# A change to a kernel

A Trainium2 kernel in Tile. Each change is traced through the code before it is run; then its result is given, and at the end why.

## The reference

~~~python
import jax, jax.numpy as jnp
from jax import lax
import numpy as np
D_MODEL = 1024
BATCH = 1
SEQ = 1024
DEPTH = 1
HGRN_EXPAND = 128
HGRN_WIDTH = D_MODEL
HGRN_HEADS = HGRN_WIDTH // HGRN_EXPAND
HGRN_HEAD_V = HGRN_WIDTH // HGRN_HEADS
HGRN_CHUNK = 16
POOL_WINDOWS = (2, 4, 8, 16)
POOL_GROUPS = len(POOL_WINDOWS)
POOL_WIDTH = D_MODEL
POOL_GROUP_DIM = POOL_WIDTH // POOL_GROUPS
D_FF = 4 * D_MODEL
IN_COLS = 4 * HGRN_WIDTH + POOL_WIDTH + 2 * D_MODEL
DEEPNORM_ALPHA = (2.0 * DEPTH) ** 0.25
DEEPNORM_BETA = (8.0 * DEPTH) ** -0.25
LN_EPS = 1e-5
RMS_EPS = 1e-6
kernel_name = "hgrn2_multiscale_pool_gated_hybrid_deepnorm"
def layer_norm(x, g, b):
    xf = x.astype(jnp.float32)
    mu = jnp.mean(xf, axis=-1, keepdims=True)
    var = jnp.mean(jnp.square(xf - mu), axis=-1, keepdims=True)
    y = (xf - mu) * lax.rsqrt(var + LN_EPS)
    return (y * g.astype(jnp.float32) + b.astype(jnp.float32)).astype(x.dtype)
def hgrn2_chunked(q, k, v, log_f):
    B, S, H, dk = q.shape
    dv = v.shape[-1]
    n = S // HGRN_CHUNK
    def to_chunks(t):
        return t.reshape(B, n, HGRN_CHUNK, H, t.shape[-1]).transpose(1, 0, 3, 2, 4)
    q, k, v, log_f = to_chunks(q), to_chunks(k), to_chunks(v), to_chunks(log_f)
    G = jnp.cumsum(log_f, axis=3)
    G_last = G[:, :, :, -1:, :]
    q_dec = q * jnp.exp(G)
    k_inv = k * jnp.exp(-G)
    k_to_end = k * jnp.exp(G_last - G)
    causal = jnp.tril(jnp.ones((HGRN_CHUNK, HGRN_CHUNK), dtype=bool))
    scores = jnp.einsum('nbhtd,nbhsd->nbhts', q_dec, k_inv)
    scores = jnp.where(causal, scores, 0.0)
    o_intra = jnp.einsum('nbhts,nbhsv->nbhtv', scores, v)
    def step(state, xs):
        q_c, k_c, v_c, decay_c = xs
        o_inter = jnp.einsum('bhtd,bhdv->bhtv', q_c, state)
        new_state = jnp.swapaxes(decay_c, -1, -2) * state + jnp.einsum('bhsd,bhsv->bhdv', k_c, v_c)
        return new_state, o_inter
    state0 = jnp.zeros((B, H, dk, dv), jnp.float32)
    _, o_inter = lax.scan(step, state0, (q_dec, k_to_end, v, jnp.exp(G_last)))
    o = o_intra + o_inter
    return o.transpose(1, 0, 3, 2, 4).reshape(B, S, H, dv)
def causal_multiscale_pool(v):
    B, S, _ = v.shape
    vg = v.reshape(B, S, POOL_GROUPS, POOL_GROUP_DIM).astype(jnp.float32)
    csum = jnp.cumsum(vg, axis=1)
    pos = jnp.arange(S)
    outs = []
    for g, w in enumerate(POOL_WINDOWS):
        c = csum[:, :, g]
        lagged = jnp.pad(c, ((0, 0), (w, 0), (0, 0)))[:, :S]
        count = jnp.minimum(pos + 1, w).astype(jnp.float32)[:, None]
        outs.append((c - lagged) / count - vg[:, :, g])
    return jnp.stack(outs, axis=2).astype(v.dtype)
def hybrid_mixer(x, w_in, lower_bound, hgrn_norm_g, w_a, w_pool, pool_scale, w_out):
    B, S, _ = x.shape
    proj = x @ w_in
    hw = HGRN_WIDTH
    splits = [hw, 2 * hw, 3 * hw, 4 * hw, 4 * hw + POOL_WIDTH, 4 * hw + POOL_WIDTH + D_MODEL]
    q, f_pre, i_val, o_gate, pool_v, gate_a, gate_b = jnp.split(proj, splits, axis=-1)
    qf = jax.nn.silu(q.astype(jnp.float32)) * (HGRN_EXPAND ** -0.5)
    lb = lower_bound.astype(jnp.float32)
    f = lb + (1.0 - lb) * jax.nn.sigmoid(f_pre.astype(jnp.float32))
    k = 1.0 - f
    log_f = jnp.log(f)
    shp = (B, S, HGRN_HEADS, HGRN_EXPAND)
    o = hgrn2_chunked(qf.reshape(shp), k.reshape(shp),
                      i_val.astype(jnp.float32).reshape(B, S, HGRN_HEADS, HGRN_HEAD_V), log_f.reshape(shp))
    o = o * lax.rsqrt(jnp.mean(jnp.square(o), axis=-1, keepdims=True) + RMS_EPS)
    o = o.reshape(B, S, hw) * hgrn_norm_g.astype(jnp.float32) * jax.nn.sigmoid(o_gate.astype(jnp.float32))
    a = o.astype(x.dtype) @ w_a
    pooled = causal_multiscale_pool(pool_v)
    b = jnp.einsum('bsgc,gcd->bsgd', pooled, w_pool).reshape(B, S, POOL_WIDTH) * pool_scale
    merged = jax.nn.sigmoid(gate_a) * a + jax.nn.sigmoid(gate_b) * b
    return merged @ w_out
def sq_relu_mlp(x, w_up, w_down):
    return jnp.square(jax.nn.relu(x @ w_up)) @ w_down
def setup_inputs(seed: int = 0) -> dict:
    key = jax.random.key(seed)
    ks = jax.random.split(key, 15)
    f32 = jnp.float32
    nrm = lambda k, s: jax.random.normal(k, s, f32)
    return {
        "x": nrm(ks[0], (BATCH, SEQ, D_MODEL)),
        "w_in": nrm(ks[1], (DEPTH, D_MODEL, IN_COLS)) * D_MODEL ** -0.5,
        "lb_logits": nrm(ks[2], (DEPTH + 1, HGRN_WIDTH)) * 0.5,
        "hgrn_norm_g": 1.0 + 0.05 * nrm(ks[3], (DEPTH, HGRN_WIDTH)),
        "w_a": nrm(ks[4], (DEPTH, HGRN_WIDTH, D_MODEL)) * HGRN_WIDTH ** -0.5,
        "w_pool": nrm(ks[5], (DEPTH, POOL_GROUPS, POOL_GROUP_DIM, POOL_GROUP_DIM)) * POOL_GROUP_DIM ** -0.5,
        "pool_scale": 1.0 + 0.05 * nrm(ks[6], (DEPTH, POOL_WIDTH)),
        "w_out": nrm(ks[7], (DEPTH, D_MODEL, D_MODEL)) * (D_MODEL ** -0.5) * DEEPNORM_BETA,
        "ln1_g": 1.0 + 0.05 * nrm(ks[8], (DEPTH, D_MODEL)),
        "ln1_b": 0.02 * nrm(ks[9], (DEPTH, D_MODEL)),
        "w_up": nrm(ks[10], (DEPTH, D_MODEL, D_FF)) * D_MODEL ** -0.5,
        "w_down": nrm(ks[11], (DEPTH, D_FF, D_MODEL)) * (D_FF ** -0.5) * DEEPNORM_BETA,
        "ln2_g": 1.0 + 0.05 * nrm(ks[12], (DEPTH, D_MODEL)),
        "ln2_b": 0.02 * nrm(ks[13], (DEPTH, D_MODEL)),
    }
def reference(x, w_in, lb_logits, hgrn_norm_g, w_a, w_pool, pool_scale, w_out,
              ln1_g, ln1_b, w_up, w_down, ln2_g, ln2_b):
    lower_bounds = jnp.cumsum(jax.nn.softmax(lb_logits.astype(jnp.float32), axis=0), axis=0)
    for l in range(DEPTH):
        mix = hybrid_mixer(x, w_in[l], lower_bounds[l], hgrn_norm_g[l], w_a[l], w_pool[l],
                           pool_scale[l], w_out[l])
        x = layer_norm(DEEPNORM_ALPHA * x + mix, ln1_g[l], ln1_b[l])
        x = layer_norm(DEEPNORM_ALPHA * x + sq_relu_mlp(x, w_up[l], w_down[l]), ln2_g[l], ln2_b[l])
    return x
_drawn_inputs = setup_inputs
def setup_inputs(seed=0):
    import zlib
    import numpy as np
    out = dict(_drawn_inputs(seed))
    spreads = {}
    factors = {'lb_logits': 6.24, 'hgrn_norm_g': 8.0, 'pool_scale': 4.593, 'ln1_b': 2.727, 'ln2_b': 2.755}
    for name, (base, spread) in spreads.items():
        noise = np.random.default_rng([zlib.crc32(name.encode()), seed]).standard_normal(out[name].shape)
        drawn = base * np.exp(spread * noise) if base else spread * noise
        out[name] = __import__('jax').numpy.asarray(drawn.astype(out[name].dtype))
    for name, factor in factors.items():
        out[name] = (out[name] * factor).astype(out[name].dtype)
    return out
~~~

## The kernel

This version passes the check below. Parts that the changes do not touch are left out, as marked.

~~~python
import math
from contextlib import ExitStack, contextmanager, nullcontext
import concourse.bass as bass
import concourse.tile as tile
from concourse import mybir
from concourse.masks import make_identity
from concourse._compat import with_exitstack
F32 = mybir.dt.float32
F32R = mybir.dt.float32r
U32 = mybir.dt.uint32
AF = mybir.ActivationFunctionType
ALU = mybir.AluOpType
_TC = dict(schedule_with_timeline_sim=True)
P = 128
S = 1024
D = 1024
FF = 4096
KT = D // P
HEADS = 8
HALF = 512
CH = HALF // P
SUB = 16
NB = HALF // SUB
# ... lines 24 to 30 stand in the diff
IDLE_PRODUCTS = 12
WINDOWS = (2, 4, 8, 16)
ALPHA = 2.0 ** 0.25
LN_EPS = 1e-5
RMS_EPS = 1e-6
QSCALE = float(P) ** -0.5
PSUM = bass.MemoryType.PSUM
@with_exitstack
def tile_hybrid_block(
    ctx: ExitStack,
    tc: tile.TileContext,
# ... lines 42 to 56 left out
):
    nc = tc.nc
    V, A, G, PE = nc.vector, nc.scalar, nc.gpsimd, nc.tensor
# ... lines 60 to 63 left out
    const = ctx.enter_context(tc.tile_pool(name="const", bufs=1))
# ... lines 65 to 67 left out
    pad = ctx.enter_context(tc.tile_pool(name="pad", bufs=1, side="right"))
    G.memset(pad.tile([P, 24], F32, name="pad_top"), 0.0)
# ... lines 70 to 72 left out
    def nm(s):
        seq[0] += 1
        return f"{s}_{seq[0]}"
    def act_tile():
        return act.tile([P, 2, HALF], F32R, tag="act", name=nm("act"))
    hg_tags = ["hg", "sc"]
    def ps_tile(tag="pj", bufs=4):
        if tag == "hg":
            hg_tags.append(hg_tags.pop(0))
            tag, bufs = hg_tags[-1], 1
        return pp.tile([P, HALF], F32, tag=tag, name=nm("ps_" + tag), bufs=bufs)
    def f(t):
        return t.bitcast(F32)
    def mm3(ps, terms):
        n = len(terms)
        for i, (wh, wl, xh, xl) in enumerate(terms):
            PE.matmul(ps, wh, xh, start=i == 0, stop=False)
            PE.matmul(ps, wh, xl, start=False, stop=False)
            PE.matmul(ps, wl, xh, start=False, stop=i == n - 1)
    def split_act(src):
        t = act_tile()
        hi, lo = t[:, 0], t[:, 1]
        A.copy(hi, src)
        V.tensor_sub(lo, src, f(hi))
        return hi, lo
    def split(src, tile_of):
        hi, lo = tile_of(), tile_of()
        A.copy(hi, src)
        V.tensor_sub(lo, src, f(hi))
        return hi, lo
    def split_into(t, src):
        hi = A.copy(t[:, 0], src)
        return V.tensor_sub(t[:, 1], src, f(t[:, 0])), hi
    ident = const.tile([P, P], F32, name="ident")
    make_identity(nc, ident)
    cmask = const.tile([P, P], F32, name="cmask")
    G.memset(cmask, 1.0)
    G.affine_select(
        out=cmask, in_=cmask, compare_op=ALU.is_ge, fill=0.0, base=0,
        pattern=[[1, P]], channel_multiplier=-1,
    )
    eps_rms = const.tile([P, 1], F32, name="eps_rms")
    G.memset(eps_rms, RMS_EPS)
    eps_ln = const.tile([P, 1], F32, name="eps_ln")
    G.memset(eps_ln, LN_EPS)
    inv_n = const.tile([P, HALO], F32, name="inv_n")
    for i in range(HALO):
        G.memset(inv_n[:, i : i + 1], 1.0 / (i + 1))
# ... lines 121 to 136 left out
    def first_tokens(name, *tags):
        for kp in range(CH):
            ps, _ = transposed(r[:CH], HALF if name == "a12" else 0, kp, tags[kp % len(tags)])
# ... lines 140 to 169 left out
    def w_blocks(src, c1, c2, tile_of=raw_tile):
        raw = tile_of(), tile_of()
        def load(*which):
            for kh in range(2):
                rows_of = src[kh * HALF : (kh + 1) * HALF, :].rearrange("(k p) c -> p k c", p=P)
                if c2 == c1 + P and len(which) == 2:
                    done = nc.sync.dma_start(
                        out=raw[kh].rearrange("p k n c -> p k (n c)"), in_=rows_of[:, :, c1 : c1 + 2 * P]
                    )
                else:
                    for n in which:
                        c = (c1, c2)[n]
                        done = nc.sync.dma_start(out=raw[kh][:, :, n], in_=rows_of[:, :, c : c + P])
            return done
        return raw, load
    def loaded_blocks(*args):
        raw, load = w_blocks(*args)
        load(0, 1)
        return raw
    def w_tile():
        return wq.tile([P, CH, P], F32R, tag="w", name=nm("w"), bufs=NW)
    def w_part(src):
        return split(src, w_tile)
    def w_diff(a, b):
        t = wq.tile([P, CH, P], F32, tag="t", name=nm("t"), bufs=2)
# ... lines 195 to 197 left out
    def c_wide(short=None):
        n_c[0] += short is None
        pool, n = (wq, 2) if (n_c[0] % 3 == 0 if short is None else short) else (ca, 4)
        return pool.tile([P, HALF + 2 * HALO], F32, tag="c", name=nm("c"), bufs=n)[:, : HALO + HALF]
    spare = []
    def c_tile(short=None):
        return spare.pop() if spare else c_wide(short)[:, HALO:]
    def c_soon():
        return c_tile(True)
    def c_late():
        return c_tile(False)
    def pair(raw, rooms, takes, pz_tag="pj", twin=False, pc_tag="pj"):
        b11, b12, b21, b22 = raw if len(raw) == 4 else (raw[kh][:, :, n] for kh in range(2) for n in range(2))
        c, ps = {}, {}
        def copied(room, ps):
            t = room()
            A.copy(t, ps)
# ... lines 215 to 234 left out
        def p1(w):
            ps["a"] = ps_tile()
            prod(ps["a"], w, "a11", True)
            c[11] = copied(rooms[0], ps["a"])
        def p2(w):
            ps["c"] = ps_tile(pc_tag, 4 if pc_tag == "pj" else 2)
            prod(ps["c"], w, "a12", True)
        def p7(w):
            ps["z"] = ps_tile(pz_tag, 4 if pz_tag == "pj" else 2)
            prod(ps["z"], w, "s3", True)
            with tc.high_priority(PRIO):
                takes[0](added(c[11], ps["c"]))
                c[22] = copied(rooms[2], ps["z"])
        def p6(w):
            prod(ps["a"], w, "s2", False)
            with tc.high_priority(PRIO):
# ... lines 251 to 253 left out
        def p4(w):
            prod(ps["z"], w, "a22", False)
            if not twin:
                with tc.high_priority(PRIO):
                    takes[2](added(c[21], ps["z"]))
        def p5(w):
            prod(ps["a"], w, "s1", False)
            with tc.high_priority(PRIO):
                takes[3](added(c[22], ps["a"]))
        def p3(w):
            prod(ps["a"], w, "s4", False)
            with tc.high_priority(PRIO):
# ... lines 266 to 268 left out
        def b_21():
            return w_part(b21)
        def b_22():
            return w_part(b22)
        return (
            ((t0,), ((t0, p1),)),
            ((b_21,), ((b_21, p2),)),
            *(
                (((t3,), ((t3, p7),)), ((t4,), ((t4, p4),)), ((t2,), ((t2, p6),)), ((t1,), ((t1, p5),)))
                if twin
                else (((t3, t2), ((t2, p6), (t3, p7))), ((t1, t4), ((t1, p5), (t4, p4))))
# ... lines 280 to 285 stand in the diff
            if made_now:
                made_now.pop(0)()
            with tc.issue_after(made_last[behind[i]]) if behind and behind[i] else nullcontext():
                ws = [{operand: operand() for operand in operands} for operands, _ in steps]
            for n in range(len(ws[0])):
                if made_now:
                    made_now.pop(0)()
# ... lines 293 to 298 stand in the diff
                with tc.issue_after(made_last[after]) if after else nullcontext():
                    second_tokens(name, tag)
            return made
        made = (
            (lambda: None, later("a22", "tr")), (later("s2", after="s3"),), (later("s1", after="s2"),),
            (later("s4", after="s1"),), (),
        )
        behind = (None, "s3", None, None, None)
        run(*(p[2 : 3] for p in pairs), made=made, behind=behind)
        run(third[:1])
        run(*(p[3 : 5] for p in pairs), made=made[1:], behind=behind[1:])
# ... lines 310 to 315 left out
    vd = [[dram(f"v{u}_{nh}", CH * HALF) for nh in range(2)] for u in range(2)]
    ca = ctx.enter_context(tc.tile_pool(name="ca", bufs=4, reuse_waits="tile"))
    wq = w_scope.enter_context(tc.tile_pool(name="wq", bufs=1, side="right", reuse_waits="tile"))
    with tc.tile_pool(name="xr", bufs=8, side="right", reuse_waits="tile") as xr:
# ... lines 320 to 324 left out
        ps = ps_tile("hg", 2)
        for _ in range(IDLE_PRODUCTS):
            PE.matmul(ps[:, P : 2 * P], ident, ident, start=True, stop=True)
        PE.transpose(ps[:, 0:32], prm_r, ident[0:32, 0:32])
        V.tensor_copy(prm, ps[:, 0:32])
        g_col, pscale = prm[:, 16:24], prm[:, 24:32]
# ... lines 331 to 336 left out
        A.activation(e01, e01, AF.Exp)
        V.tensor_add(lb, e01[:, 0:8], e01[:, 8:16])
        V.reciprocal(lb, lb)
        V.tensor_mul(lb, lb, e01[:, 0:8])
        V.tensor_scalar(one_lb, lb, -1.0, 1.0, ALU.mult, ALU.add)
# ... lines 342 to 351 left out
        def act_rows():
            return [f(act_tile()) for _ in range(2)]
        def wide_rows():
            return [xr.tile([P, CH, HALF], F32, tag="b", name=nm("b"), bufs=1)]
        def raw_tile_rows():
            return [raw_tile().rearrange("p k n c -> p (k n c)").rearrange("p (k c) -> p k c", c=HALF) for _ in range(2)]
# ... lines 358 to 366 left out
        for k0, k1 in ((0, 1), (1, 2), (2, 4)):
            load_x(0, slice(k0 * P, k1 * P))
            load_block(b11, 0, 0, (k0, k1))
        load_x(0, slice(HALF, D))
        load_block(b21, 1, 0)
        load_x(1, slice(0, HALF))
        load_block(b22, 1, 1)
        load_block(b12, 0, 1)
        load_x(1, slice(HALF, D))
# ... lines 376 to 378 left out
        def three(ps, w, name, k, c, first):
            t = slice(c * P, (c + 1) * P)
            th, tl = xp[name][k][:, 0, t], xp[name][k][:, 1, t]
            PE.matmul(ps, th, w[k][0], start=first, stop=False, skip_group_check=True)
            PE.matmul(ps, th, w[k][1], start=False, stop=False, skip_group_check=True)
            PE.matmul(ps, tl, w[k][0], start=False, stop=k == CH - 1, skip_group_check=True)
        chain = [ps_tile() for _ in range(CH)]
        def onto_chain(w, name, first, take):
            for k in range(CH):
                for c in range(CH):
                    three(chain[c], w, name, k, c, first and k == 0)
            with tc.high_priority(PRIO):
# ... lines 391 to 394 left out
                ps = ps_tile("hg", 2)
# ... lines 396 to 403 left out
        def copied(rooms, room):
            def take(c, ps):
                rooms[c] = room()
                A.copy(rooms[c], ps)
# ... lines 408 to 414 left out
        def take_p6(c, ps):
            made_last["p6"] = taken["s2", c] = V.tensor_add(c21[c], c21[c], ps).ins
# ... lines 417 to 420 left out
        def take_p3(c, ps):
            t = c_soon()
            A.copy(t, ps)
            put(0, 1, c, t)
        first_tokens("a11", "tr", "tr", "hg", "hg")
        w = parts(b11)
        first_tokens("a12", "tr")
# ... lines 428 to 430 left out
        second_tokens("s3", "tr")
# ... lines 432 to 436 left out
        second_tokens("a22", "tr")
        c22_rooms = iter(r[CH:])
        by_rows(w, "s3", copied(c22, lambda: next(c22_rooms)[:, :HALF]))
# ... lines 440 to 465 left out
    od = [[dram(f"o{h}_{u}") for u in range(2)] for h in range(HEADS)]
    ogd = [[dram(f"og{h}_{u}") for u in range(2)] for h in range(HEADS)]
    gad = [[dram(f"ga{j}_{u}") for u in range(2)] for j in range(8)]
    gbd = [[dram(f"gb{j}_{u}") for u in range(2)] for j in range(8)]
    pod = [[dram(f"po{j}_{u}") for u in range(2)] for j in range(8)]
    pbd = [[dram(f"pb{j}_{u}") for u in range(2)] for j in range(8)]
    osd = {name: [dram(f"{name}_{kp}") for kp in range(CH)] for name in ("s1", "s2", "s3", "s4")}
    merged = [[None] * KT for _ in range(2)]
# ... lines 474 to 478 left out
    def loaded(src, tile_of):
        t = tile_of()
        nc.sync.dma_start(out=t, in_=src)
        return t
    def o_operand(name):
        where = dict(a11=lambda kp: od[kp][0], a12=lambda kp: od[kp + CH][0], a22=lambda kp: od[kp + CH][1])
        for kp in range(CH):
            src = where[name](kp) if name in where else osd[name][kp]
            xp[name][kp] = act_tile()
            split_into(xp[name][kp], loaded(src, c_tile))
    def o_sums(kp, tile_of=c_tile):
        a11, a21, a12, a22 = (loaded(od[k][u], tile_of) for k, u in ((kp, 0), (kp, 1), (kp + CH, 0), (kp + CH, 1)))
        V.tensor_add(a22, a21, a22)
        V.tensor_sub(a21, a11, a21)
        V.tensor_sub(a11, a22, a11)
        V.tensor_sub(a12, a12, a11)
        for name, t in zip(("s3", "s2", "s1", "s4"), (a21, a11, a22, a12)):
            nc.sync.dma_start(out=osd[name][kp], in_=t)
    hg_scope = ExitStack()
    hgp = hg_scope.enter_context(tc.tile_pool(name="hgp", bufs=1, reuse_waits="tile"))
    mg_scope = ExitStack()
    with tc.tile_pool(name="tmp", bufs=1, side="right", reuse_waits="tile") as tmp:
# ... lines 501 to 513 stand in the diff
        def small(tag, shape, bufs=2):
            n = math.prod(shape[1:])
# ... lines 516 to 522 stand in the diff
            def take_f(u):
                def take(src):
                    t = fs[u] = fs[u] or tt("f")
                    A.activation(t, src, AF.Sigmoid)
                    A.activation(t, t, AF.Identity, bias=lb[:, h : h + 1], scale=one_lb[:, h : h + 1])
                return take
            def take_q(u):
                def take(src):
                    t = qs[u] = tt("q")
                    A.activation(t, src, AF.Sigmoid)
                    V.scalar_tensor_tensor(t, src, QSCALE, t, ALU.mult, ALU.mult)
                return take
            run(pair(
# ... lines 536 to 542 stand in the diff
        def output_gates(h):
            def take(dst, src=False):
                def put(t):
                    s = c_late() if src else t
                    A.activation(s, t, AF.Sigmoid)
                    nc.sync.dma_start(out=dst, in_=s)
                return put
            run(pair(
                loaded_blocks(w_in, 3 * D + h * P, 3 * D + (h + 1) * P), (c_soon, c_late, c_late),
                (take(ogd[h][0]), take(ogd[h + 1][0], True), take(ogd[h][1]), take(ogd[h + 1][1])),
            ))
        def gates(j):
            spare = j == KT - 1
            rooms = [lambda tag=tag: tt(tag) for tag in ("q", "f", "og")] if spare else (c_soon, c_late, c_late)
            def take(dst, src=None, more=None):
                def put(t):
                    s = (tt("v") if spare else c_late()) if src else t
                    more_of = loaded(more, lambda: tt("v")) if more is not None else None
                    A.activation(s, t, AF.Sigmoid)
                    if more_of is not None:
                        V.tensor_mul(s, s, more_of)
                    nc.sync.dma_start(out=dst if more is None else more, in_=s)
# ... lines 565 to 570 left out
        def pool_products(g):
            tags = iter(("q", "f", "og", "v") * 3)
            def room(dtype=F32):
                return tt(next(tags), dtype)
# ... lines 575 to 577 left out
            for u in range(2):
                pl = [split(loaded(pod[2 * g + i][u], room), row_tile) for i in range(2)]
                for i in range(2):
                    w = slice(i * P, (i + 1) * P)
                    j = 2 * g + i
                    t = room() if j == KT - 1 else loaded(gbd[j][u], room)
                    ps = ps_tile()
                    mm3(ps, [(wh[:, c, w], wl[:, c, w], *pl[c]) for c in range(2)])
                    if j == KT - 1:
                        A.activation(t, ps, AF.Copy, scale=pscale[:, j : j + 1])
                    else:
                        V.scalar_tensor_tensor(t, ps, pscale[:, j : j + 1], t, ALU.mult, ALU.mult)
                    nc.sync.dma_start(out=pbd[j][u], in_=t)
        def pooled(g):
            j, win = 2 * g, WINDOWS[g]
            def mean(c, u):
                for lo in (QUARTER, 0):
                    pv = c[:, lo : lo + HALO + QUARTER]
                    cur = pv
                    for lev in range(g + 1):
                        s = 1 << lev
                        nx = small("pA" if lev % 2 == 0 else "pC", [P, HALO + QUARTER + HALO], 1)[:, : HALO + QUARTER]
                        V.tensor_add(nx[:, 2 * s - 1 :], cur[:, 2 * s - 1 :], cur[:, s - 1 : HALO + QUARTER - s])
                        cur = nx
                    n = HALO
                    if u == 0 and lo == 0:
# ... lines 604 to 606 left out
                    V.scalar_tensor_tensor(pv[:, n:], cur[:, n:], 1.0 / win, pv[:, n:], ALU.mult, ALU.subtract)
# ... lines 608 to 610 left out
            before = small("bef", [P, HALO])
# ... lines 612 to 614 left out
            def first(c, i):
                G.memset(c[:, :HALO], 0.0)
# ... lines 617 to 621 left out
            def take_11(_):
                c = wide[0][0]
                A.copy(before, c[:, HALF:])
                first(c, 0)
            def take_21(_):
                c = wide[0][1]
                A.copy(c[:, :HALO], before)
                second(c, 0)
            def take_12(ps):
                c, c22 = c_wide(True), wide[1][1]
                A.copy(c[:, HALO:], ps)
                A.copy(c22[:, :HALO], c[:, HALF:])
                first(c, 1)
                second(c22, 1)
            run(pair(
                loaded_blocks(w_in, 4 * D + j * P, 4 * D + (j + 1) * P),
                (lambda: room(0, 0), lambda: room(0, 1), lambda: room(1, 1)), (take_11, take_12, take_21, lambda _: None),
            ))
        def blk(t):
            return t.rearrange("p (b s) -> p b s", s=SUB)
        def pairs_of(t):
            return t.rearrange("p (b e s) -> p b e s", e=2, s=SUB)
        def half64(t, e):
# ... lines 645 to 795 stand in the diff
        def mg_tile(tag, bufs):
            return lambda: (pk[0] if tag == "ga" else mg).tile([P, HALF], F32, tag=tag, name=nm(tag), bufs=bufs)
        pk, parked, wo = [], {}, []
        def out_row(raw, tile_of):
            hi, lo = tile_of()
            A.copy(hi, raw)
            V.tensor_sub(lo, raw, f(hi))
            wo.append((hi, lo))
        def parts_of(tile_of):
            def two():
                t = tile_of()
                return t[:, 0], t[:, 1]
            return two
        def gated(j, u, park):
            def take(src):
                t = loaded(gad[j][u], mg_tile("ga", 12))
                V.tensor_mul(t, t, src)
                V.tensor_add(t, t, loaded(pbd[j][u], mg_tile("gb", 2)))
# ... lines 814 to 818 left out
        def mg_raw():
            return mg.tile([P, CH, 2, P], F32, tag="raw", name=nm("raw"), bufs=3)
        def a_pair(p):
# ... lines 822 to 824 left out
            return pair(raw, (c_tile, room, room), takes, "hg", True)
# ... lines 826 to 828 left out
        def out_rows_of(*ks):
            for k in ks:
                out_row(loaded(w_out[k * P : (k + 1) * P, :HALF], mg_tile("gb", 2)), parts_of(act_tile))
# ... lines 832 to 840 left out
    with tc.tile_pool(name="pk", bufs=1, side="right", reuse_waits="tile") as parking:
# ... lines 842 to 849 left out
        for i, after in enumerate(then):
# ... lines 851 to 855 left out
    def stats(t, cc, st):
        V.bn_stats(st[:, cc], t[:, cc * HALF : (cc + 1) * HALF])
    def layer_norm(t, st, gamma, beta, fast=0):
        mv = stat.tile([P, 4], F32, tag="lmv", name=nm("lmv"), bufs=4)
        mean, rstd = mv[:, 0:1], mv[:, 2:3]
        V.bn_aggr(mv[:, 0:2], st)
        A.activation(rstd, mv[:, 1:2], AF.Sqrt, bias=eps_ln)
        if fast:
            parts = [slice(i, i + D // fast) for i in range(0, D, D // fast)]
            for w in parts:
                V.scalar_tensor_tensor(t[:, w], t[:, w], mean, gamma[:, w], ALU.subtract, ALU.mult)
            V.reciprocal(rstd, rstd)
            for w in parts:
                V.scalar_tensor_tensor(t[:, w], t[:, w], rstd, beta[:, w], ALU.mult, ALU.add)
            return
        V.reciprocal(rstd, rstd)
        V.tensor_scalar(mv[:, 3:4], mean, rstd, -1.0, ALU.mult, ALU.mult)
        A.activation(t, t, AF.Identity, bias=mv[:, 3:4], scale=rstd)
        V.tensor_mul(t, t, gamma)
        G.tensor_add(t, t, beta)
    def stat_tile():
        return stat.tile([P, 2, 6], F32, tag="lst", name=nm("lst"), bufs=8)
    def ln_params(tile_of, *srcs):
        out = []
        for src in srcs:
            out.append(tile_of())
            nc.scalar.dma_start(out=out[-1], in_=src.to_broadcast([P, D]))
        return out
    NP = FF // P // 2
    hid = [[hd.tile([P, HALF], F32, tag=f"h{i}_{s}", name=f"h{i}_{s}") for s in range(7)] for i in range(NP)]
    xd = [hd.tile([P, D], F32, tag=f"x{t}", name=f"x{t}") for t in range(8)]
    xt[0] = [c_tile() for _ in range(CH)]
    with tc.tile_pool(name="wo", bufs=1, side="right", reuse_waits="tile") as mp:
# ... lines 889 to 925 left out
    def down_rows(b, out):
        rows_of = w_down[b * M * 2 * P : (b + 1) * M * 2 * P, :].rearrange("(n s p) c -> s p n c", s=2, p=P)
        def load(s, n, behind):
            with tc.issue_after(behind.ins):
                nc.sync.dma_start(out=out[s][:, n : n + 2], in_=rows_of[s][:, n : n + 2])
        return [lambda behind, s=s, n=n: load(s, n, behind) for s in range(2) for n in range(0, M, 2)]
    with tc.tile_pool(name="up", bufs=1, side="right", reuse_waits="tile") as up:
# ... lines 933 to 943 left out
        def units(i, raw):
# ... lines 945 to 951 left out
            def last(src):
# ... lines 953 to 968 left out
            return pair(raw, (c_tile,) * 3, (take(0), last, take(2), take(3)), "hg", i < 2, "tr" if i == 2 else "pj")
# ... lines 970 to 972 left out
        for _, load in blocks:
# ... lines 974 to 994 left out
        for i in range(3, NP):
            raw, load = up_blocks(i)
# ... lines 997 to 1008 left out
        def turn(ring):
# ... lines 1010 to 1029 left out
        NBLK = NP // M
        banks = [[ps_tile() for _ in range(CH)], [ps_tile(tag, 2) for tag in ("hg", "hg", "tr", "tr")]]
# ... lines 1032 to 1096 left out
    for b in range(NBLK):
        if b:
            ws = ws_nxt
        last = b == NBLK - 1
# ... lines 1101 to 1126 left out
        _, _, chain, fresh, (_, nh) = ends[i]
# ... lines 1128 to 1140 left out
def kernel(**inputs):
# ... lines 1142 to 1148 left out
    for name in _INS:
        a = _np.ascontiguousarray(inputs[name])
        arrays[f"in_{name}_dram"] = a
        args.append(nc.dram_tensor(f"in_{name}_dram", a.shape, _mybir.dt.from_np(a.dtype), kind="ExternalInput").ap())
    for i, (shape, dtype) in enumerate(_OUTS):
        dt = _mybir.dt.from_np(_np.dtype(dtype))
        args.append(nc.dram_tensor(f"out_{i}_dram", shape, dt, kind="ExternalOutput").ap())
# ... lines 1156 to 1160 left out
~~~

## The check

Each version is built for the chip and then run in the instruction-level simulator with its race detector on. The run must end, and the outputs must be finite and agree with the reference within bounds. A version can fail by a data race, a semaphore race, a deadlock, NaN or inf, wrong values, a read of memory that it has not written, or a refusal by the build. The simulator fills memory that was never written with NaN and refuses most reads of bytes that still belong to an earlier tile. Tile gives a tile its slot at its first write; tiles of one tag take their slots in the order in which the code first writes them, while other ready work may be reordered; a deadlock over slots is found when the kernel is built. The race detector takes semaphore waits and drains, with what follows from them, as order. Queue order serves between TensorE's matmuls and transposes, except in the row-tile case below; on another engine it does not order a compute instruction's write after an earlier compute instruction's read, whatever the distance. It also counts as data races, when nothing orders them, two engines on one PSUM bank and 32-partition quadrant, reads included; two matmuls from different row tiles of one tiling mode into one bank and quadrant; and two Pool instructions in which different Q7 cores both read or both write the same 16 partitions, the cores being counted from each operand's start partition. A wait on an engine's compute instruction covers its earlier compute instructions. Most reads of SBUF or PSUM bytes last written under another tensor's name are refused, padding included.

## Change 1, to the kernel above

~~~diff
--- before.py
+++ after.py
@@ -24,7 +24,14 @@
 HALO = 16
 LINE = 16
 NW = 10
-PRIO_LAST = 3000
+PER_HALF = 8.9
+TURN_BACK = 4
+TURNS_AHEAD = 3
+ORDER = (
+    ("inputs", 1), ("pooled", 0), ("gates", 0), ("inputs", 2), ("output_gates", 2), ("inputs", 3), ("pooled", 1),
+    ("gates", 1), ("inputs", 4), ("output_gates", 4), ("inputs", 5), ("pooled", 2), ("gates", 2), ("inputs", 6),
+    ("output_gates", 6), ("pooled", 3), ("inputs", 7), ("gates", 3), ("gates", 4), ("gates", 5), ("gates", 6),
+)
 PRIO_WHOLE = 6000
 QUARTER = HALF // 2
 PRIO = 60
@@ -280,6 +287,7 @@
             ),
             ((b_22,), ((b_22, p3),)),
         )
+    turning = [iter(())]
     def run(*pairs, made=(), behind=()):
         for i, steps in enumerate(zip(*pairs)):
             made_now = list(made[i]) if made else []
@@ -293,6 +301,7 @@
                 for w, (_, products) in zip(ws, steps):
                     operand, product = products[n]
                     product(w[operand])
+                    next(turning[0], None)
     def run_second(pairs, third):
         def later(name, tag=None, after=None):
             def made():
@@ -501,13 +510,13 @@
         starts = hgp.tile([P, NB // 2, SUB], F32, name="starts")
         G.memset(starts, 0.0)
         G.memset(starts[:, :, 0:1], 1.0)
-        att = [hgp.tile([P, CH, P], F32, name=f"att{i}") for i in range(1)]
-        for t in att:
-            G.memset(t, 0.0)
+        att = hgp.tile([P, CH, P], F32, name="att")
+        G.memset(att, 0.0)
         hg_tags.remove("sc")
         sc = pp.tile([P, HALF], F32, tag="sc", name="sc", bufs=1)
         V.memset(sc, 0.0)
-        RINGS = dict(q=3, f=3, og=2, v=2, tA=2, tC=2, st=2)
+        first_of = starts.rearrange("p b s -> p (b s)")
+        RINGS = dict(q=3, f=3, og=2, v=2, tA=2, tH=2, st=2)
         def tt(tag, dtype=F32):
             pool = tmp if tag in ("q", "f", "og", "v") else hgp
             return pool.tile([P, HALF], dtype, tag=tag, name=nm(tag), bufs=RINGS.get(tag, 1))
@@ -516,7 +525,7 @@
             t = hgp.tile([P, max(n, LINE)], F32, tag=tag, name=nm(tag), bufs=bufs)[:, :n]
             return t if len(shape) == 2 else t.rearrange("p (a b) -> p a b", b=shape[2])
         def head_inputs(h, behind=()):
-            fs, qs = [None, None], [None, None]
+            fs, qs = inputs[h] = [None, None], [None, None]
             def room_f():
                 fs[1] = tt("f")
                 return fs[1]
@@ -536,7 +545,6 @@
                 loaded_blocks(w_in, h * P, D + h * P), (c_soon, c_late, room_f),
                 (take_q(0), take_f(0), take_q(1), take_f(1)),
             ), behind=behind)
-            return fs, qs
         def values(h, u):
             src = vd[u][h // CH].rearrange("p (c d) -> p c d", d=HALF)[:, :, h % CH * P : (h % CH + 1) * P]
             return loaded(src, lambda: tmp.tile([P, CH, P], F32, tag="v", name=nm("v"), bufs=RINGS["v"]))
@@ -645,151 +653,205 @@
             return t.rearrange("p (c e b s) -> p c e b s", e=2, b=2, s=2 * SUB)[:, :, e]
         def bc(a, shape):
             return a.unsqueeze(len(a.shape)).to_broadcast(shape)
-        def hgrn(h, u, ft, q, v, og, state):
-            fd = tt("tA")
-            for i in range(2):
-                w = slice(i * QUARTER, (i + 1) * QUARTER)
-                V.tensor_tensor_scan(fd[:, w], starts.rearrange("p b s -> p (b s)"), ft[:, w], 1.0, ALU.max, ALU.mult)
-            k = ft
-            A.activation(k, ft, AF.Identity, bias=cmask[:, P - 1 : P], scale=-1.0)
-            r = tt("tC")
-            for i in range(CH):
-                w = slice(i * P, (i + 1) * P)
-                V.reciprocal(r[:, w], fd[:, w])
-            T = small("T", [P, NB])
-            G.tensor_copy(T, blk(fd)[:, :, SUB - 1])
-            T2 = T.rearrange("p (b e) -> p b e", e=2)
-            p32 = small("p32", [P, CH, 4])
-            p32f = p32.rearrange("p c b -> p (c b)")
-            G.tensor_mul(p32f, T2[:, :, 0], T2[:, :, 1])
-            p64 = small("p64", [P, CH, 2])
-            p32p = p32f.rearrange("p (b e) -> p b e", e=2)
-            G.tensor_mul(p64.rearrange("p c e -> p (c e)"), p32p[:, :, 0], p32p[:, :, 1])
-            dec = small("dec", [P, CH])
-            G.tensor_mul(dec, p64[:, :, 0], p64[:, :, 1])
-            eq = small("eq", [P, CH, 4])
-            G.memset(eq[:, :, 0:1], 1.0)
-            G.tensor_copy(eq[:, :, 1], p32[:, :, 0])
-            G.tensor_copy(eq[:, :, 2], p64[:, :, 0])
-            G.tensor_mul(eq[:, :, 3], p64[:, :, 0], p32[:, :, 2])
-            ek = small("ek", [P, CH, 4])
-            G.memset(ek[:, :, 3:4], 1.0)
-            G.tensor_copy(ek[:, :, 2], p32[:, :, 3])
-            G.tensor_copy(ek[:, :, 1], p64[:, :, 1])
-            G.tensor_mul(ek[:, :, 0], p64[:, :, 1], p32[:, :, 1])
-            V.tensor_mul(q, q, fd)
-            kc = tt("tD")
-            V.tensor_mul(kc, k, r)
-            kr = tt("tE")
-            V.tensor_mul(blk(kr), blk(kc), bc(T, [P, NB, SUB]))
-            A.copy(pairs_of(kc)[:, :, 0], pairs_of(kr)[:, :, 0])
-            qc = tt("tF")
-            A.copy(pairs_of(qc)[:, :, 1], pairs_of(q)[:, :, 1])
-            V.tensor_mul(
-                pairs_of(qc)[:, :, 0], pairs_of(q)[:, :, 0],
-                bc(pairs_of(r)[:, :, 0, SUB - 1], [P, NB // 2, SUB]),
-            )
-            V.tensor_mul(pairs_of(q)[:, :, 1], pairs_of(q)[:, :, 1], bc(T2[:, :, 0], [P, NB // 2, SUB]))
-            V.tensor_mul(pairs_of(kr)[:, :, 0], pairs_of(kr)[:, :, 0], bc(T2[:, :, 1], [P, NB // 2, SUB]))
-            q64 = hgp.tile([P, CH, 2, 32], F32, tag="q64", name=nm("q64"))
-            k64 = hgp.tile([P, CH, 2, 32], F32, tag="k64", name=nm("k64"))
-            A.copy(q64[:, :, 0], half64(q, 1)[:, :, 0])
-            V.tensor_mul(q64[:, :, 1], half64(q, 1)[:, :, 1], bc(p32[:, :, 2], [P, CH, 32]))
-            A.copy(k64[:, :, 1], half64(kr, 0)[:, :, 1])
-            V.tensor_mul(k64[:, :, 0], half64(kr, 0)[:, :, 0], bc(p32[:, :, 1], [P, CH, 32]))
-            qi = tt("tA")
-            b32 = lambda t: t.rearrange("p (b s) -> p b s", s=32)
-            V.tensor_mul(b32(qi), b32(q), bc(eq.rearrange("p c b -> p (c b)"), [P, 16, 32]))
-            ke = tt("tC")
-            V.tensor_mul(b32(ke), b32(kr), bc(ek.rearrange("p c b -> p (c b)"), [P, 16, 32]))
-            pt = ps_tile("tr", 2)
-            for c in range(CH - u):
-                PE.transpose(pt[:, c * P : (c + 1) * P], ke[:, c * P : (c + 1) * P], ident)
-            ket = tt("tH")
-            A.copy(ket[:, : (CH - u) * P], pt[:, : (CH - u) * P])
-            ds = ps_tile("hg", 2)
-            for c in range(CH - u):
-                PE.matmul(ds[:, c * P : (c + 1) * P], ket[:, c * P : (c + 1) * P], v[:, c], start=True, stop=True)
-            st = tt("st")
-            for c in range(CH - u):
-                o = st[:, c * P : (c + 1) * P]
-                if state is None and c == 0:
-                    V.tensor_copy(o, ds[:, 0:P])
+        def chunk(c):
+            return slice(c * P, (c + 1) * P)
+        def b32(t):
+            return t.rearrange("p (b s) -> p b s", s=32)
+        class Half:
+            def __init__(self, h, u, before):
+                self.h, self.u, self.before = h, u, before
+            def prepare(self):
+                h, u = self.h, self.u
+                ft, q = inputs[h][0][u], inputs[h][1][u]
+                fd = tt("tA")
+                for i in range(2):
+                    w = slice(i * QUARTER, (i + 1) * QUARTER)
+                    V.tensor_tensor_scan(fd[:, w], first_of, ft[:, w], 1.0, ALU.max, ALU.mult)
+                to_end = tt("tC")
+                G.memset(to_end[:, HALF - 1 :], 1.0)
+                yield
+                V.tensor_tensor_scan(
+                    to_end[:, HALF - 2 : QUARTER - 1 : -1], ft[:, HALF - 1 : QUARTER : -1], first_of[:, 1:],
+                    1.0, ALU.mult, ALU.max,
+                )
+                V.tensor_tensor_scan(
+                    to_end[:, QUARTER - 1 :: -1], ft[:, QUARTER : 0 : -1], first_of, 0.0, ALU.mult, ALU.max,
+                )
+                k = ft
+                A.activation(k, ft, AF.Identity, bias=cmask[:, P - 1 : P], scale=-1.0)
+                rT = small("rT", [P, NB])
+                V.reciprocal(rT, blk(fd)[:, :, SUB - 1])
+                rT2 = rT.rearrange("p (b e) -> p b e", e=2)
+                T = small("T", [P, NB])
+                G.tensor_copy(T, blk(fd)[:, :, SUB - 1])
+                T2 = T.rearrange("p (b e) -> p b e", e=2)
+                p32 = small("p32", [P, CH, 4])
+                p32f = p32.rearrange("p c b -> p (c b)")
+                G.tensor_mul(p32f, T2[:, :, 0], T2[:, :, 1])
+                p64 = small("p64", [P, CH, 2])
+                p32p = p32f.rearrange("p (b e) -> p b e", e=2)
+                G.tensor_mul(p64.rearrange("p c e -> p (c e)"), p32p[:, :, 0], p32p[:, :, 1])
+                self.dec = small("dec", [P, CH])
+                G.tensor_mul(self.dec, p64[:, :, 0], p64[:, :, 1])
+                self.eq = eq = small("eq", [P, CH, 4])
+                G.memset(eq[:, :, 0:1], 1.0)
+                G.tensor_copy(eq[:, :, 1], p32[:, :, 0])
+                G.tensor_copy(eq[:, :, 2], p64[:, :, 0])
+                G.tensor_mul(eq[:, :, 3], p64[:, :, 0], p32[:, :, 2])
+                ek = small("ek", [P, CH, 4])
+                G.memset(ek[:, :, 3:4], 1.0)
+                G.tensor_copy(ek[:, :, 2], p32[:, :, 3])
+                G.tensor_copy(ek[:, :, 1], p64[:, :, 1])
+                G.tensor_mul(ek[:, :, 0], p64[:, :, 1], p32[:, :, 1])
+                yield
+                V.tensor_mul(q, q, fd)
+                self.kr = kr = tt("tE")
+                V.tensor_mul(kr, k, to_end)
+                yield
+                self.kc = kc = tt("tD")
+                A.copy(pairs_of(kc)[:, :, 0], pairs_of(kr)[:, :, 0])
+                V.tensor_mul(pairs_of(kc)[:, :, 1], pairs_of(kr)[:, :, 1], bc(rT2[:, :, 1], [P, NB // 2, SUB]))
+                self.qc = qc = tt("tF")
+                A.copy(pairs_of(qc)[:, :, 1], pairs_of(q)[:, :, 1])
+                V.tensor_mul(pairs_of(qc)[:, :, 0], pairs_of(q)[:, :, 0], bc(rT2[:, :, 0], [P, NB // 2, SUB]))
+                yield
+                V.tensor_mul(pairs_of(q)[:, :, 1], pairs_of(q)[:, :, 1], bc(T2[:, :, 0], [P, NB // 2, SUB]))
+                V.tensor_mul(pairs_of(kr)[:, :, 0], pairs_of(kr)[:, :, 0], bc(T2[:, :, 1], [P, NB // 2, SUB]))
+                self.ke = ke = to_end
+                V.tensor_mul(b32(ke), b32(kr), bc(ek.rearrange("p c b -> p (c b)"), [P, 16, 32]))
+                yield
+                self.q64 = q64 = hgp.tile([P, CH, 2, 32], F32, tag="q64", name=nm("q64"))
+                self.k64 = k64 = hgp.tile([P, CH, 2, 32], F32, tag="k64", name=nm("k64"))
+                A.copy(q64[:, :, 0], half64(q, 1)[:, :, 0])
+                V.tensor_mul(q64[:, :, 1], half64(q, 1)[:, :, 1], bc(p32[:, :, 2], [P, CH, 32]))
+                A.copy(k64[:, :, 1], half64(kr, 0)[:, :, 1])
+                V.tensor_mul(k64[:, :, 0], half64(kr, 0)[:, :, 0], bc(p32[:, :, 1], [P, CH, 32]))
+                self.q = q
+            def turn_keys(self):
+                n = CH - self.u
+                pt = ps_tile("tr", 2)
+                for c in range(n):
+                    PE.transpose(pt[:, chunk(c)], self.ke[:, chunk(c)], ident)
+                self.ket = tt("tH")
+                A.copy(self.ket[:, : n * P], pt[:, : n * P])
+            def scores(self):
+                def score(part, lo, keys, queries):
+                    PE.matmul(sc[part : part + 32, lo : lo + queries.shape[-1]], keys, queries, start=True, stop=True)
+                for c in range(CH):
+                    for b in range(4):
+                        lo = c * P + b * 32
+                        score(b * 32, lo, self.kc[:, lo : lo + 32], self.qc[:, lo : lo + 32])
+                for c in range(CH):
+                    for b in (0, 2):
+                        lo = c * P + b * 32
+                        score(b * 32, lo + 32, self.kr[:, lo : lo + 32], self.q[:, lo + 32 : lo + 64])
+                for c in range(CH):
+                    PE.matmul(
+                        sc[0:64, c * P + 64 : (c + 1) * P],
+                        self.k64[:, c].rearrange("p a b -> p (a b)"),
+                        self.q64[:, c].rearrange("p a b -> p (a b)"),
+                        start=True, stop=True,
+                    )
+                V.copy_predicated(
+                    att, cmask.bitcast(U32).unsqueeze(1).to_broadcast([P, CH, P]),
+                    sc.rearrange("p (c t) -> p c t", t=P),
+                )
+            def far_queries(self):
+                self.qi = tt("tA")
+                V.tensor_mul(b32(self.qi), b32(self.q), bc(self.eq.rearrange("p c b -> p (c b)"), [P, 16, 32]))
+            def prev(self, c):
+                if c:
+                    return self.st[:, chunk(c - 1)]
+                return self.before.st[:, chunk(CH - 1)] if self.u else None
+            def states(self):
+                n = CH - self.u
+                ds = ps_tile("hg", 2)
+                for c in range(n):
+                    PE.matmul(ds[:, chunk(c)], self.ket[:, chunk(c)], self.v[:, c], start=True, stop=True)
+                self.st = tt("st")
+                for c in range(n):
+                    o, prev = self.st[:, chunk(c)], self.prev(c)
+                    if prev is None:
+                        V.tensor_copy(o, ds[:, chunk(c)])
+                    else:
+                        V.scalar_tensor_tensor(o, prev, self.dec[:, c : c + 1], ds[:, chunk(c)], ALU.mult, ALU.add)
+            def load(self):
+                self.v = values(self.h, self.u)
+                self.og = loaded(ogd[self.h][self.u], lambda: tt("og"))
+            def outputs(self):
+                o = ps_tile("hg", 2)
+                for c in range(CH):
+                    w, prev = chunk(c), self.prev(c)
+                    PE.matmul(o[:, w], att[:, c], self.v[:, c], start=True, stop=prev is None)
+                    if prev is not None:
+                        PE.matmul(o[:, w], self.qi[:, w], prev, start=False, stop=True)
+                ss = small("ss", [P, CH])
+                self.on = on = tt("tH")
+                for c in range(CH):
+                    A.activation(on[:, chunk(c)], o[:, chunk(c)], AF.Square, accum_out=ss[:, c : c + 1])
+                A.activation(ss, ss, AF.Sqrt, bias=eps_rms, scale=1.0 / P)
+                V.reciprocal(ss, ss)
+                for c in range(CH):
+                    A.activation(on[:, chunk(c)], o[:, chunk(c)], AF.Copy, scale=ss[:, c : c + 1])
+            def turn_outputs(self):
+                pt = ps_tile("tr", 2)
+                for c in range(CH):
+                    PE.transpose(pt[:, chunk(c)], self.on[:, chunk(c)], ident)
+                V.scalar_tensor_tensor(self.og, pt, g_col[:, self.h : self.h + 1], self.og, ALU.mult, ALU.mult)
+                nc.sync.dma_start(out=od[self.h][self.u], in_=self.og)
+        def recurrence():
+            def half(n, before):
+                return Half(*divmod(n, 2), before) if n < 2 * HEADS else None
+            now, old, at = half(0, None), None, 0.0
+            now.load()
+            for _ in now.prepare():
+                yield
+            for _ in range(TURNS_AHEAD):
+                yield
+            for n in range(2 * HEADS + 1):
+                if old:
+                    old.outputs()
+                if now:
+                    now.turn_keys()
+                    now.scores()
+                yield
+                if now:
+                    now.far_queries()
+                nxt = half(n + 1, now) if now else None
+                pieces = nxt.prepare() if nxt else iter(())
+                at += PER_HALF
+                for turn in range(1, round(at) - round(at - PER_HALF)):
+                    if turn == TURN_BACK:
+                        if old:
+                            old.turn_outputs()
+                        if now:
+                            now.states()
+                        if nxt:
+                            nxt.load()
+                        if old and old.u and old.h >= CH:
+                            last = old.h == HEADS - 1
+                            tags = iter(("tD", "tE", "tF", "tC"))
+                            o_sums(old.h - CH, (lambda: tt(next(tags))) if last else c_tile)
+                    else:
+                        next(pieces, None)
+                    yield
+                for _ in pieces:
+                    pass
+                now, old = nxt, now
+        inputs = [None] * HEADS
+        head_inputs(0, (None, None, "p6", None, None))
+        with tc.manual_schedule(engines={mybir.EngineType.PE}):
+            turns = turning[0] = recurrence()
+            output_gates(0)
+            for what, j in ORDER:
+                if what == "inputs":
+                    head_inputs(j)
                 else:
-                    prev = state[:, 3 * P :] if c == 0 else st[:, (c - 1) * P : c * P]
-                    V.scalar_tensor_tensor(o, prev, dec[:, c : c + 1], ds[:, c * P : (c + 1) * P], ALU.mult, ALU.add)
-            def score(part, lo, keys, queries):
-                PE.matmul(sc[part : part + 32, lo : lo + queries.shape[-1]], keys, queries, start=True, stop=True)
-            for c in range(CH):
-                for b in range(4):
-                    lo = c * P + b * 32
-                    score(b * 32, lo, kc[:, lo : lo + 32], qc[:, lo : lo + 32])
-            for c in range(CH):
-                for b in (0, 2):
-                    lo = c * P + b * 32
-                    score(b * 32, lo + 32, kr[:, lo : lo + 32], q[:, lo + 32 : lo + 64])
-            for c in range(CH):
-                PE.matmul(
-                    sc[0:64, c * P + 64 : (c + 1) * P],
-                    k64[:, c].rearrange("p a b -> p (a b)"),
-                    q64[:, c].rearrange("p a b -> p (a b)"),
-                    start=True, stop=True,
-                )
-            at = att[(2 * h + u) % 1]
-            V.copy_predicated(
-                at, cmask.bitcast(U32).unsqueeze(1).to_broadcast([P, CH, P]),
-                sc.rearrange("p (c t) -> p c t", t=P),
-            )
-            o = ps_tile("hg", 2)
-            for c in range(CH):
-                w = slice(c * P, (c + 1) * P)
-                first = state is None and c == 0
-                PE.matmul(o[:, w], at[:, c], v[:, c], start=True, stop=first)
-                if not first:
-                    prev = state[:, 3 * P :] if c == 0 else st[:, (c - 1) * P : c * P]
-                    PE.matmul(o[:, w], qi[:, w], prev, start=False, stop=True)
-            ss = small("ss", [P, CH])
-            on = tt("tH")
-            for c in range(CH):
-                w = slice(c * P, (c + 1) * P)
-                A.activation(on[:, w], o[:, w], AF.Square, accum_out=ss[:, c : c + 1])
-            A.activation(ss, ss, AF.Sqrt, bias=eps_rms, scale=1.0 / P)
-            V.reciprocal(ss, ss)
-            for c in range(CH):
-                w = slice(c * P, (c + 1) * P)
-                A.activation(on[:, w], o[:, w], AF.Copy, scale=ss[:, c : c + 1])
-            pt = ps_tile("tr", 2)
-            for c in range(CH):
-                PE.transpose(pt[:, c * P : (c + 1) * P], on[:, c * P : (c + 1) * P], ident)
-            V.scalar_tensor_tensor(og, pt, g_col[:, h : h + 1], og, ALU.mult, ALU.mult)
-            nc.sync.dma_start(out=od[h][u], in_=og)
-            return st
-        EXTRAS = {(h, 1): (("pooled", h),) for h in range(4)}
-        EXTRAS[4, 1] = (("gates", 0),)
-        EXTRAS[5, 1] = ("gates", 1), ("o_sums", 0)
-        EXTRAS[6, 1] = ("gates", 2), ("o_sums", 1)
-        EXTRAS[7, 0] = (("gates", 3),)
-        EXTRAS[7, 1] = (
-            ("gates", 4), ("o_sums", 2), ("pool_products", 0), ("gates", 5), ("pool_products", 1), ("gates", 6), ("pool_products", 2), ("pool_products", 3), ("gates", 7),
-        )
-        nxt = head_inputs(0, (None, None, "p6", None, None))
-        output_gates(0)
-        for h in range(HEADS):
-            fs, qs = nxt
-            state = None
-            for u in range(2):
-                v, og = values(h, u), loaded(ogd[h][u], lambda: tt("og"))
-                with tc.high_priority(PRIO_LAST) if (h, u) == (HEADS - 1, 1) else nullcontext():
-                    state = hgrn(h, u, fs[u], qs[u], v, og, state)
-                    if (h, u) == (HEADS - 1, 1):
-                        tags = iter(("tD", "tE", "tF", "tC"))
-                        o_sums(h - CH, lambda: tt(next(tags)))
-                if h + 1 < HEADS and u:
-                    nxt = head_inputs(h + 1)
-                    if h % 2:
-                        output_gates(h + 1)
-                for what, j in EXTRAS.get((h, u), ()):
-                    dict(gates=gates, pooled=pooled, pool_products=pool_products, o_sums=o_sums)[what](j)
+                    dict(gates=gates, pooled=pooled, output_gates=output_gates)[what](j)
+            for _ in turns:
+                pass
+            for what, j in (("pool_products", 0), ("pool_products", 1), ("pool_products", 2), ("pool_products", 3), ("gates", 7)):
+                dict(gates=gates, pool_products=pool_products)[what](j)
         hg_scope.close()
         hg_tags.append("sc")
         mg = mg_scope.enter_context(tc.tile_pool(name="mg", bufs=1, reuse_waits="tile"))
~~~

### Trace

1. Hunks in order.
 - Constants: `PER_HALF`, `TURN_BACK`, `TURNS_AHEAD` and `ORDER` replace `PRIO_LAST`.
 - `turning = [iter(())]` is added, and `run` calls `next(turning[0], None)` after each product.
 - `att` becomes one tile; `first_of` is a 256-column view of `starts`; `RINGS` drops `tC` to 1 and gives `tH` 2.
 - `head_inputs` stores into `inputs[h]` instead of returning.
 - `hgrn` becomes class `Half`; r by reciprocal becomes the backward scan `to_end` (tag tC), and `rT` is a new small tag.
 - `recurrence()` is a generator over 16 halves, touching tags tA, tC, tD, tE, tF, tH, st, v, og, q, f and PSUM tags tr, hg, sc.
 - The driver sets `turning[0]` under `manual_schedule`, then runs `output_gates(0)`, `ORDER`, the drain, and the pool products.

2. Scan shapes. First backward scan: output columns 510 to 256, 255 elements; `ft[:, HALF - 1 : QUARTER : -1]` is 511 to 257, 255; `first_of[:, 1:]` is 255. Column 511 is set to 1 by the memset. At column 495, i=15 reads first_of[16]=1, so max(product, 1)=1, the end of a 16-block. At column 510, first_of[1]=0 and the state is ft[511]·1. Second scan: 255 to 0 and 256 to 1, 256 each, with first_of[0]=1 making column 255 equal to 1. Shapes and block ends agree.

3. Is the algebra kept? `kr = k * to_end` is k times the product to the block's end, formerly k·r·T. Odd blocks of kc are kr/T = k·r, even blocks are kr, as before. qc even blocks multiply by 1/T of the even block, which is the former r at column SUB-1. `ke` overwrites `to_end` only after `kr` has consumed it. The values match.

4. Ring tC, one slot. Half n+1's memset of `to_end` is in the first piece at iteration n, turn 1. `turn_keys` of half n, the last reader of `ke`, stands at the start of iteration n. Likewise tD, tE, tF, q64 and k64 are last read in `scores` or earlier pieces of iteration n. No later reader is needed for the reuse.

5. Rings of two. tA goes fd0, qi0, fd1, qi1: qi1 can take fd1's slot, whose last readers stand in half 1's `prepare`, and fd2 takes qi0's after `old.outputs()` at the start of iteration 1. tH goes ket0, on0, ket1, on1: on1 takes on0's slot after `turn_outputs` of half 0 at iteration 1, turn 4. st: st2 takes st0's slot at iteration 2, after outputs of half 1 (which read `before.st`) at that iteration's start. v and og: `nxt.load()` at turn 4 follows the last readers of half n-1. dec: dec2 is written in iteration 1, states of half 0 ran in iteration 0. No slot cycle appears here.

6. PSUM. `hg_tags.remove("sc")` leaves ["hg"], so tag hg has one bank; ds (turn 4) is read out by V, then o is taken at the next iteration. Banks: pj 4, tr 2, hg 1, sc 1, total 8. `att` is read by `old.outputs()` before `now.scores()` rewrites it. State prefixes: u=1 builds three chunks, and `prev(c)` reads at most chunk 2 of its own st; chunk 3 of the earlier half exists since u=0 builds four.

7. Turn arithmetic. A pair has seven products (p1, p2, p6, p7, p5, p4, p3 when not twin), so seven turns. Turns 1 to 7 lie in `output_gates(0)`, and entry i of `ORDER` holds turns 8+7i to 14+7i. Iteration n's first yield is turn 9+round(8.9n); its turn 1 is one later and its load is four later.
 - Half 2 prepares at turn 19; inputs(1) ends at turn 14.
 - Half 4 loads at turn 40; output_gates(2) holds turns 36 to 42, and `takes[0]` in p7, its fourth product, comes at 39. The store precedes the load by one turn.
 - Half 8 loads at turn 75; output_gates(4) stores ogd[4][0] at turn 74.
 - Half 12 loads at turn 111, stored at 109.
 - Half 14 prepares at turn 126; inputs(7) holds turns 120 to 126, and the next call follows the product, so the inputs are set.
 The middle and late trips close, with little margin.

8. The first trip: is ogd[0][0] written before half 0 loads it? A generator body does not start at its creation; `turns = turning[0] = recurrence()` only creates it. Then `output_gates(0)` calls `run`, which issues p1 and then `next(turning[0], None)`. That first call executes `now.load()`, hence `self.og = loaded(ogd[self.h][self.u], lambda: tt("og"))` with h=0, u=0, and the DMA is issued from ogd[0][0].

9. What writes ogd[0][0]? Only `take(ogd[h][0])`, the first entry of `output_gates`' takes. It is called in p7 by `takes[0](added(c[11], ps["c"]))`, product 4, so turn 4 at the earliest in code order. p1 calls no take. `head_inputs(0)` ran earlier but has take_q and take_f only. The former code ran `output_gates(0)` whole before `loaded(ogd[h][u], ...)`. The load therefore stands before the first store in the traced code. A dependency tracker can only make the later store wait for this read; it cannot feed the read with the store. The manual schedule names PE only, but no reordering can reverse a read-then-write pair on one buffer without breaking that dependency.

10. Consequence. The DMA reads a DRAM buffer that no instruction has written. `dram()` is left out, so whether the build objects or the simulator does is unseen. If the bytes merely flowed, they would be NaN: og multiplies in `V.scalar_tensor_tensor(self.og, pt, g_col..., self.og, ...)` and goes to od[0][0], then into o_sums(0). v0 is not affected: `vd` belongs to the earlier phase, whose stores are in left-out lines.

11. Other places. For half 1, og[0][1] loads at turn 13, after output_gates(0) ended at 7. Slots q and f (three each): head 1's fourth tile q11 comes at product 13, after far_queries of half 0 at turn 10; f at product 11 reuses f00, whose last reader is kr at turn 3. `o_sums(3)` runs after `turn_outputs` of half 15. `pool_products` and `gates(7)` follow every gbd store for j ≤ 6. Nothing here fails sooner.

12. Weighing. The read of ogd[0][0] ahead of its only store is certain on every schedule, and occurs at the first turn of the recurrence. Slot deadlocks and races were not found in the traced trips. The forecast is a refused read of unwritten memory; NaN on the way is the alternative form of the same fault.

Verdict before the run: it reads memory that it has not written, or goes out of bounds (chance of passing: 5 in 100).

### Result

The version produced NaN or inf.

~~~text
NonfiniteError: og0_0_914 has 65536 nan elements, 100%
~~~

## Trying a fix

Steps 8 and 9 found it: `og0_0_914` with 65536 NaN elements is all of one P by HALF buffer (128 · 512), ogd[0][0], read by `now.load()` on turn 1, before its store on turn 4. A repair that moves `load()` whole has to run it after that store yet before `states()` reads `self.v`; delaying the whole generator would disturb the q and f rings.

~~~diff
--- before.py
+++ after.py
@@ -804,9 +804,9 @@
                 return Half(*divmod(n, 2), before) if n < 2 * HEADS else None
             now, old, at = half(0, None), None, 0.0
-            now.load()
             for _ in now.prepare():
                 yield
             for _ in range(TURNS_AHEAD):
                 yield
+            now.load()
             for n in range(2 * HEADS + 1):
                 if old:
~~~

`prepare` yields five times and `TURNS_AHEAD` three, so the load falls on turn 9, after the store on turn 4 and after `output_gates(0)` ends on turn 7. `states()` of half 0 reads `self.v` only on turn 13. The v and og first writes keep their order, and no tile or turn is added. Later loads have a margin of one or two turns by count. A race that the NaN hid remains the main risk. Chance of passing: 84 in 100.

The patched version passed the check.

The run confirms the later load, though the patched version was not run on a chip. The patch cures the fault. It gives up starting half 0's two loads during `prepare`; v0's load could have stayed early if, as step 10 takes it, the `vd` stores in the left-out lines stand before it. "Later loads have a margin of one or two turns" is false of all but halves 4, 8 and 12: half 1 loads at turn 13, after `output_gates(0)` ended at 7. That delaying the generator "would disturb" the rings went untested.

## Why change 1 failed

Dependencies follow traced order: a store traced after a read can only wait behind it, and never feeds it. The order of this load and store is read from the code, and the message bears it out: the whole buffer was NaN. In the passing kernel `output_gates(0)` ran whole before the head loop's `loaded(ogd[h][u], ...)`. A chip would be harmed (not run): the load would fetch whatever the DRAM held, and that scales half 0's output.

The trace in hindsight. The cause was reached, in steps 8 and 9.

Step 12 is false in "refused read of unwritten memory": the check reported NaN, which steps 10 and 12 had named as the alternative. Step 10 left that open because `dram()` is not printed; the result settles it.

Step 11's "f at product 11 reuses f00" rests on left-out lines, since `takes[1]` stands in p6 or p3, neither printed whole. If in p3, product 11 takes the third, free f slot, and the fourth f tile comes at product 14.

The margins of step 7 recount correctly: 40 against 39, 75 against 74, 111 against 109. The patched version leaves those loads where they were, and its pass agrees with them. It also shows that no second fault stops the check.

To carry over. When straight-line code becomes a generator advanced from inside other work, find the `next` that reaches each load, beginning with the first, and check that the store which feeds the load is traced before it.
